# A change to a kernel

A Trainium2 kernel in raw Bass. Each change is traced through the code before it is run; then its result is given, and at the end why.

## The inputs

From the reference program:

~~~python
D_MODEL = 1024
BATCH = 1
SEQ = 512
DEPTH = 1
SB_HEADS = 8
SB_HEAD_DIM = 64
SB_WIDTH = SB_HEADS * SB_HEAD_DIM
Q_BLOCK = 128
CONV_GROUPS = 8
CONV_GROUP_DIM = 64
CONV_WIDTH = CONV_GROUPS * CONV_GROUP_DIM
CONV_KSIZE = 3
N_BRANCHES = 2
N_GROUPS = 4
EXPERTS_PER_GROUP = 8
N_EXPERTS = N_GROUPS * EXPERTS_PER_GROUP
TOP_K_IN_GROUP = 2
D_EXPERT = 256
NORM_EPS = 1e-6
IN_SIZES = (SB_WIDTH, SB_WIDTH, SB_WIDTH, CONV_WIDTH, CONV_WIDTH, CONV_WIDTH, D_MODEL, D_MODEL)
IN_PROJ_WIDTH = sum(IN_SIZES)
IN_SPLITS = tuple(int(s) for s in np.cumsum(IN_SIZES)[:-1])
GRID_W = 64
CTX_LEN = 256
EPS = 1e-6
N_HEADS = 8
N_KV_HEADS = 2
HEAD_DIM = 64
AXIS_ROPE_DIM = HEAD_DIM // 2
ROPE_THETA = 10000.0
HY_DIM = D_MODEL // 2
HY_ORDER = 2
HY_SHORT = 3
HY_EMB_BANDS = 16
HY_EMB_DIM = 1 + 2 * HY_EMB_BANDS
HY_FFN = 64
HY_FAST_DECAY = 0.3
HY_SLOW_DECAY = 1.5
HY_TARGET = 1e-2
Q_DIM = N_HEADS * HEAD_DIM
KV_DIM = N_KV_HEADS * HEAD_DIM
HY_COLS = (HY_ORDER + 1) * HY_DIM
def setup_inputs(seed=0):
    out = dict(first_inputs(seed))
    for name, value in second_inputs(seed + 1).items():
        if name != "x":
            out[name + "_2"] = value
    return out
def setup_inputs(seed=0):
    import zlib
    import numpy as np
    out = dict(_drawn_inputs(seed))
    spreads = {}
    factors = {'k_norm_g': 3.023,
     'b_router_group': 3.774,
     'b_router_expert': 2.779,
     'ctx_2': 3.385,
     'ada_b_2': 2.683,
     'norm_mix_g_2': 6.455,
     'norm_ffn_g_2': 28.336,
     'q_norm_g_2': 36.821,
     'k_norm_g_2': 38.227,
     'hy_conv_b_2': 6.514,
     'hf_b1_2': 7.449,
     'hf_b2_2': 6.213,
     'hf_b3_2': 4.853,
     'hf_freq_2': 8.0,
     'final_norm_g_2': 7.887}
    for name, (base, spread) in spreads.items():
        noise = np.random.default_rng([zlib.crc32(name.encode()), seed]).standard_normal(out[name].shape)
        drawn = base * np.exp(spread * noise) if base else spread * noise
        out[name] = __import__('jax').numpy.asarray(drawn.astype(out[name].dtype))
    for name, factor in factors.items():
        out[name] = (out[name] * factor).astype(out[name].dtype)
    return out
~~~

## The kernel

This version passes the check below. Parts that the changes do not touch are left out, as marked.

~~~python
import math
import numpy as np
import concourse.bass as bass
from concourse import mybir
S = 512
D = 1024
EPS = 1e-6
BIG = 1.0e30
PCOLS = {}
_n = 0
for _name, _w in [("g1", 8), ("gf1", 8), ("qg1", 1), ("kg1", 1), ("cw", 12), ("rb", 36), ("ab", 48),
                  ("g2", 8), ("gf2", 8), ("gfin", 8), ("qg2", 1), ("kg2", 1), ("hcw", 36), ("hcb", 12),
                  ("hb1", 1), ("hb2", 1), ("hb3", 1), ("hfr", 1), ("cc", 16)]:
    PCOLS[_name] = (_n, _n + _w)
    _n += _w
PTOTAL = _n
CNAMES = ["ident", "ones", "blk", "linc", "smask", "nmask", "iota", "rot"]
class Engine:
    def __init__(self, sem):
        self.sem, self.n, self.items, self.seen = sem, 0, [], {}
    def wait(self, *toks):
        for t in toks:
            if t is None:
                continue
            if isinstance(t, list):
                self.wait(*t)
                continue
            sem, val = t
            if self.seen.get(id(sem), 0) < val:
                self.seen[id(sem)] = val
                self.items.append((None, sem, val))
    def do(self, fn, *after, sig=True):
        self.wait(*after)
        if not sig:
            self.items.append((fn, None, 0))
            return None
        self.n += 1
        self.items.append((fn, self.sem, 1))
        return (self.sem, self.n)
    def last(self):
        return (self.sem, self.n) if self.n else None
    def run(self, eng):
        for fn, sem, val in self.items:
            if fn is None:
                eng.wait_ge(sem, val)
            else:
                ins = fn()
                if sem is not None:
                    ins.then_inc(sem, val)
class Counter:
    def __init__(self, sem):
        self.sem, self.n = sem, 0
class Place:
    def __init__(self, ap, sem=None):
        self.ap, self.free, self.counter = ap, [], Counter(sem)
class Pool:
    def __init__(self, places):
        self.q = list(places)
    def get(self):
        return self.q.pop(0)
    def put(self, place, *toks):
        place.free = list(toks)
        self.q.append(place)
def program(nc, A, out):
    f32 = mybir.dt.float32
    u32 = mybir.dt.uint32
    bf16 = mybir.dt.bfloat16
    f32r = mybir.dt.float32r
    ALU = mybir.AluOpType
    ACT = mybir.ActivationFunctionType
    AX = mybir.AxisListType
    from contextlib import ExitStack
    ctx = ExitStack()
    with ctx:
        def sb(name, cols, dt=f32, stack=None, side=None):
            return (stack or ctx).enter_context(nc.sbuf_tensor(name, [128, cols], dt, side=side))
        early, ring = ExitStack(), ExitStack()
        def sem(name):
            return ctx.enter_context(nc.semaphore(name))
        def dsem(name):
            return Counter(sem(name))
        v, a, t = nc.vector, nc.scalar, nc.tensor
        PE, DVE, SC, GP, SP = (Engine(sem(n)) for n in ("s_pe", "s_dve", "s_act", "s_pool", "s_sp"))
        def dma(queue, eng, counter, dst, src, *after):
            counter.n += 16
            sem_ = counter.sem
            queue.wait(*after)
            queue.items.append((lambda: eng.dma_start(dst, src), sem_, 16))
            return (sem_, counter.n)
        def dma_call(queue, counter, call, *after):
            counter.n += 16
            queue.wait(*after)
            queue.items.append((call, counter.sem, 16))
            return (counter.sem, counter.n)
        X = sb("X", 8 * S)[:, :].rearrange("p (k n) -> p k n", k=8)
        NSLOT = 4
        slots = Pool([Place(sb(f"W{i}", 4096, f32, ring, "right")[:, :], sem(f"s_w{i}")) for i in range(NSLOT)])
        NA = 46
        TMP = sb("tmp", 5 * S)
        CST = sb("cst", len(CNAMES) * 128)
        PAR = sb("par", PTOTAL)
        MODS = sb("mods", 136)
        TID = sb("tid", 4, u32)
        H = sb("H", 8 * S, f32, early)[:, :].rearrange("p (k n) -> p k n", k=8)
        arena = sb("arena", NA * S, f32, early)
        area = [NA, arena]
        banks = Pool([Place(ctx.enter_context(nc.psum_tensor(f"P{i}", [128, 512], f32))[:, :]) for i in range(8)])
        Wd = nc.dram_tensor("w_scratch", [16, 128, 128 * 32], f32).ap()
        NT = 39
        Hd = nc.dram_tensor("h_rows", [S, D], f32).ap()
        Ad = nc.dram_tensor("a_scratch", [32, 128, 4 * S], f32).ap()
        Yd = nc.dram_tensor("y_rows", [128 * NT, D], f32).ap()
        def reg(at, n):
            assert at + n <= area[0]
            return area[1][:, at * S:(at + n) * S]
        def tiles(at, n):
            return reg(at, n).rearrange("p (k n) -> p k n", k=n)
        def cst(name):
            i = CNAMES.index(name)
            return CST[:, i * 128:(i + 1) * 128]
        def par(name, i=None):
            lo, hi = PCOLS[name]
            return PAR[:, lo:hi] if i is None else PAR[:, lo + i:lo + i + 1]
        ident, ones, blk = cst("ident"), cst("ones"), cst("blk")
        tmp = [TMP[:, i * S:(i + 1) * S] for i in range(5)]
        def tt(out_, in0, in1, op, *after):
            return DVE.do(lambda: v.tensor_tensor(out=out_, in0=in0, in1=in1, op=op), *after)
        def ts(out_, in0, s1, s2, op0, op1, *after):
            if op1 is None:
                return DVE.do(lambda: v.tensor_scalar(out=out_, in0=in0, scalar1=s1, scalar2=None, op0=op0), *after)
            return DVE.do(lambda: v.tensor_scalar(out=out_, in0=in0, scalar1=s1, scalar2=s2, op0=op0, op1=op1), *after)
        def stt(out_, in0, s, in1, op0, op1, *after):
            return DVE.do(lambda: v.scalar_tensor_tensor(out=out_, in0=in0, scalar=s, in1=in1, op0=op0, op1=op1), *after)
        def vcopy(out_, in_, *after):
            return DVE.do(lambda: v.tensor_copy(out_, in_), *after)
        def act(out_, in_, fn, *after, bias=None, scale=None, acc=None):
            kw = {}
            if bias is not None:
                kw["bias"] = bias
            if scale is not None:
                kw["scale"] = scale
            if acc is not None:
                kw["accum_out"] = acc
            return SC.do(lambda: a.activation(out_, in_, fn, **kw), *after)
        def mms(out_, pairs, *after, start=True, stop=True):
            PE.wait(*after)
            n = len(pairs)
            tok = None
            for i, (l, r, *ready) in enumerate(pairs):
                PE.wait(*ready)
                st, sp = start and i == 0, stop and i == n - 1
                tok = PE.do(lambda l=l, r=r, st=st, sp=sp: t.matmul(out_, l, r, start=st, stop=sp), sig=i == n - 1)
            return tok
        def transpose(out_, in_, *after, sig=True):
            return PE.do(lambda: t.transpose(out_, in_, ident), *after, sig=sig)
        MUL, ADD, SUB = ALU.mult, ALU.add, ALU.subtract
        def split(hi, lo, x, *after, on=None):
            t1 = act(hi, x, ACT.Copy, *after)
            if on is GP:
                return GP.do(lambda: nc.gpsimd.tensor_tensor(out=lo, in0=x, in1=hi.bitcast(f32), op=SUB), t1)
            return tt(lo, x, hi.bitcast(f32), SUB, t1)
        def three(wh, wl, xh, xl):
            return [(wh, xh), (wh, xl), (wl, xh)]
        def load(pieces, *after):
            s = slots.get()
            tok = None
            for lo, hi, view, src in pieces:
                dst = s.ap[:, lo:hi]
                if view:
                    dst = view(dst)
                tok = dma(SP, nc.sync, s.counter, dst, src, s.free, *after)
            s.ready = tok
            return s
        k8 = lambda ap: ap.rearrange("p (k n) -> p k n", k=8)
        k4 = lambda ap: ap.rearrange("p (k n) -> p k n", k=4)
        k2 = lambda ap: ap.rearrange("p (k n) -> p k n", k=2)
        def load_cols(w, lo, hi):
            n = hi - lo
            return load([(0, 8 * n, k8, w[:, lo:hi].rearrange("(k p) n -> p k n", p=128))])
        def load_half(w):
            return load([(0, 4096, k4, w.rearrange("(k p) n -> p k n", p=128))])
# ... lines 182 to 188 left out
        for e in (PE, DVE, SC, GP):
            e.wait(t_c, t_p)
        last_r = [None]
        def factor(srcs, lhs, inv, n, *after, each=None):
            b = banks.get()
            PE.wait(b.free)
            sq_free = factor_sq
            tok = None
# ... lines 197 to 212 left out
        def norm(src, gain, each):
            r, tr = factor([src[:, k, :] for k in range(8)], ones, 1.0 / D, S, each=each)
            toks = []
            for k in range(8):
                toks.append(stt(H[:, k, :], src[:, k, :], gain(k), r, MUL, MUL, tr))
            last_r[0] = toks[-1]
            return toks
        def proj(slot, c, h_tok, width=512):
            b = banks.get()
            w = slot.ap[:, 0:8 * width].rearrange("p (k n) -> p k n", k=8)
            tok = mms(b.ap, [(w[:, k, c * 128:(c + 1) * 128], H[:, k, :], h_tok[k]) for k in range(8)], b.free, slot.ready)
            return b, tok
        def drain(gen):
            for _ in gen:
                pass
        def mixed(*gens):
            gens = list(gens)
            while gens:
                for g in list(gens):
                    try:
                        yield next(g)
                    except StopIteration:
                        gens.remove(g)
        def mix(*gens):
            drain(mixed(*gens))
        def beside(main, other, n):
            k = 0
            for _ in main:
                k += n
                while k >= 1:
                    k -= 1
                    next(other, None)
        t_h = norm(X, lambda k: par("g1", k), t_x)
        Q, K, V, AT = tiles(0, 4), tiles(4, 4), tiles(8, 4), tiles(12, 4)
        CB, CC, CU = tiles(16, 4), tiles(20, 4), tiles(24, 4)
        GA, GB = tiles(28, 8), tiles(36, 8)
        w_in = A["w_in"]
        def head_norm(dst, t0, gain):
            r, tr = factor([dst], blk, 1.0 / 64, S, t0)
            t1 = stt(dst, dst, gain, r, MUL, MUL, tr)
            last_r[0] = t1
            return t1
        t_q, t_k, t_v = [None] * 4, [None] * 4, [None] * 4
        def project_qkv():
            raw_q, raw_k = [None] * 4, [None] * 4
            for which, dst, raw_ in ((0, Q, raw_q), (1, K, raw_k)):
                s = load_cols(w_in, which * 512, which * 512 + 512)
                for c in range(4):
                    b, tok = proj(s, c, t_h)
                    raw_[c] = act(dst[:, c, :], b.ap, ACT.Copy, tok)
                    banks.put(b, raw_[c])
                    if which:
                        t_q[c] = head_norm(Q[:, c, :], raw_q[c], par("qg1", 0))
                slots.put(s, tok)
            s = load_cols(w_in, 1024, 1536)
            w = k8(s.ap)
            for c in range(4):
                b = banks.get()
                tok = mms(b.ap, [(H[:, k, c * 128:(c + 1) * 128], w[:, k, :]) for k in range(8)], b.free, s.ready, t_h)
                t_v[c] = act(V[:, c, :], b.ap, ACT.Copy, tok)
                banks.put(b, t_v[c])
                t_k[c] = head_norm(K[:, c, :], raw_k[c], par("kg1", 0))
            slots.put(s, tok)
        project_qkv()
        MOD, SCC = MODS[:, 0:96].rearrange("p (k n) -> p k n", n=2), MODS[:, 96:112].rearrange("p (k n) -> p k n", n=2)
        G2, GF2 = MODS[:, 112:128], MODS[:, 128:136]
        ft = [sb(f"ft{i}", S, f32, early)[:, :] for i in range(2)]
        t_g2 = None
        def ada():
# ... lines 282 to 285 left out
            for i in range(12):
# ... lines 287 to 289 left out
                for x in range(2):
                    t1 = ts(ft[x], w[:, 0, :], SCC[:, 0, x:x + 1], None, MUL, None, s.ready, t_sc, red[x])
                    for k in range(1, 8):
                        t1 = stt(ft[x], w[:, k, :], SCC[:, k, x:x + 1], ft[x], MUL, ADD, t1)
                        if k == 4:
                            yield
                    end.append(t1)
                    yield
                    b = banks.get()
                    tok = mms(b.ap, [(ones, ft[x])], b.free, t1)
                    f4 = ft[x].rearrange("p (c n) -> p c n", c=4)
                    t2 = tt(f4, b.ap.rearrange("p (c n) -> p c n", c=4), eye, MUL, tok)
                    banks.put(b, t2)
                    red[x] = DVE.do(lambda i=i, x=x, f4=f4: v.tensor_reduce(out=MOD[:, 4 * i:4 * i + 4, x:x + 1].rearrange("p k n -> p (k n)"),
                                                                  in_=f4, axis=AX.X, op=ADD), t2)
                slots.put(s, end)
            t_mod = tt(MOD, MOD, par("ab").unsqueeze(2).broadcast_to([128, 48, 2]), ADD, red)
            for w in range(2):
                t_g2 = stt(G2[:, 8 * w:8 * w + 8], MOD[:, 8:16, w], 1.0, par("g2"), ADD, MUL, t_mod)
            t_g2 = stt(GF2, MOD[:, 32:40, 0], 1.0, par("gf2"), ADD, MUL, t_mod, t_g2)
        OFF = [0, 512, 896, 1152]
        ZB = [reg(36, 10)[:, 0:1280], reg(36, 10)[:, 1280:2560]]
        EB = [reg(36, 10)[:, 2560:3840], reg(36, 10)[:, 3840:5120]]
        pv_tok = [None] * 8
        t_at = [None] * 8
        in_free = [None] * 8
        def attention():
            for h in range(8):
                j, po = h // 2, 64 * (h % 2)
                Z, E = ZB[h % 2], EB[h % 2]
                tz = None
                for i in range(4):
                    n = 512 - 128 * i
                    b = banks.get()
                    tok = mms(b.ap[:, 0:n], [(K[po:po + 64, j, i * 128:(i + 1) * 128], Q[po:po + 64, j, i * 128:512])],
                              b.free, t_q[j], t_k[j])
                    tz = act(Z[:, OFF[i]:OFF[i] + n], b.ap[:, 0:n], ACT.Copy, tok, pv_tok[h - 2] if h >= 2 else None, scale=0.125)
                    banks.put(b, tz)
                t1 = act(E, Z, ACT.Abs, tz, in_free[h - 2] if h >= 2 else None)
                t2 = act(E, E, ACT.Exp, t1, scale=-1.0)
                t3 = act(E, E, ACT.Ln, t2, bias=1.0)
                t4 = stt(E, Z, 0.0, E, ALU.max, ADD, t3)
                for i in range(4):
                    d = E[:, OFF[i]:OFF[i] + 128]
                    t5 = tt(d, d, cst("smask"), MUL, t4)
                yield
                te = None
                for i in range(4):
                    n = 512 - 128 * i
                    b = banks.get()
                    PE.wait(b.free, t5)
                    for jj in range(i, 4):
                        l = cst("linc") if jj == i else ones
                        o = (jj - i) * 128
                        tok = PE.do(lambda b=b, l=l, o=o, jj=jj, i=i, n=n, E=E: t.matmul(
                            b.ap[:, o:n], l, E[:, OFF[jj]:OFF[jj] + 512 - 128 * jj], start=jj == i, stop=jj == 3),
                            sig=jj == 3)
                    z = Z[:, OFF[i]:OFF[i] + n]
                    t6 = tt(z, z, b.ap[:, 0:n], SUB, tok, tz)
                    banks.put(b, t6)
                    t7 = tt(z[:, 0:128], z[:, 0:128], cst("nmask"), ADD, t6)
                in_free[h] = tok
                te = act(Z, Z, ACT.Exp, t7)
                yield
                b = banks.get()
                PE.wait(b.free, te, t_v)
                for i in range(4):
                    tok = PE.do(lambda i=i, b=b, Z=Z, h=h, po=po: t.matmul(
                        b.ap[po:po + 64, 128 * i:512], V[:, i, h * 64:(h + 1) * 64],
                        Z[:, OFF[i]:OFF[i] + 512 - 128 * i], start=i == 0, stop=i == 3), sig=i == 3)
                pv_tok[h] = tok
                t_at[h] = act(AT[po:po + 64, j, :], b.ap[po:po + 64, :], ACT.Copy, tok)
                banks.put(b, t_at[h])
                yield
        t_cv = [None] * 4
        t_ga = [None] * 8
        def conv_gates():
            t_cb, t_cc = [None] * 4, [None] * 4
            for dst, lo, toks in ((CB, 1536, t_cb), (CC, 2048, t_cc)):
                s = load_cols(w_in, lo, lo + 512)
                for c in range(4):
                    b, tok = proj(s, c, t_h)
                    toks[c] = act(dst[:, c, :], b.ap, ACT.Copy, tok)
                    banks.put(b, toks[c])
                    yield
                slots.put(s, tok)
            s = load_cols(w_in, 2560, 3072)
            for c in range(4):
# ... lines 378 to 383 left out
                t3 = stt(y[:, 1:S], cu[:, 0:S - 1], cw(1), y[:, 1:S], MUL, ADD, t2)
                t4 = stt(y[:, 2:S], cu[:, 0:S - 2], cw(0), y[:, 2:S], MUL, ADD, t3)
                t_cv[c] = tt(y, y, CB[:, c, :], MUL, t4, t_cb[c])
                yield
            slots.put(s, tok)
            for half in range(2):
                s = load_cols(w_in, 3072 + half * 512, 3584 + half * 512)
# ... lines 391 to 399 left out
        t_gb = [None] * 8
        def gates(dst, w, lo, toks, *after):
            for half in range(2):
                s = load_cols(w, lo + half * 512, lo + half * 512 + 512)
                for c in range(4):
                    b, tok = proj(s, c, t_h)
                    i = half * 4 + c
                    toks[i] = act(dst[:, i, :], b.ap, ACT.Sigmoid, tok, *after)
                    banks.put(b, toks[i])
                    yield
                slots.put(s, tok)
# ... lines 411 to 427 left out
        def out_proj(w, M, t_m, add):
            toks = []
            for half in range(2):
                s = load_cols(w, half * 512, half * 512 + 512)
                wv = k8(s.ap)
                for c in range(4):
                    b = banks.get()
                    tok = mms(b.ap, [(wv[:, k, c * 128:(c + 1) * 128], M[:, k, :], t_m[k]) for k in range(8)], b.free, s.ready)
                    toks.append(add(half * 4 + c, b, tok))
                    banks.put(b, toks[-1])
                slots.put(s, tok)
            return toks
# ... lines 440 to 443 left out
        def small(n):
            base[0] += n
            return scr[:, base[0] - n:base[0]]
        WR = small(8 * 36).rearrange("p (k n) -> p k n", k=8)
# ... lines 448 to 453 left out
        LG = small(4 * 36).rearrange("p (k n) -> p k n", k=4)
# ... lines 455 to 458 left out
        t1 = DVE.do(lambda: v.memset(L8, -BIG), t_lg)
        t_l8 = vcopy(L8[:, :, 0:4], LG[:, :, 0:4], t1)
        M8, E8, V8, WI, NM, SM, EX, ND, W0, W1, OG, I8f, J8f = (
            small(32).rearrange("p (k n) -> p k n", k=4) for _ in range(13))
        UI = small(32).bitcast(u32).rearrange("p (k n) -> p k n", k=4)
        UJ = small(32).bitcast(u32).rearrange("p (k n) -> p k n", k=4)
        iota = cst("iota")
        R4 = range(4)
        def each(f, *after):
            return [f(q) for q in R4]
        ta = [DVE.do(lambda q=q: v.max(M8[:, q, :], L8[:, q, :]), t_l8) for q in R4]
        tb = [DVE.do(lambda q=q: v.max_index(UI[:, q, :], M8[:, q, :], L8[:, q, :]), ta[q]) for q in R4]
        tc = vcopy(I8f, UI, tb)
        td = ts(NM, M8, -1.0, None, MUL, None, ta)
        tex = [act(EX[:, q, 0:4], L8[:, q, 0:4], ACT.Exp, td, bias=NM[:, q, 0:1], acc=SM[:, q, 0:1]) for q in R4]
# ... lines 474 to 479 left out
        tb = [DVE.do(lambda q=q: v.max_index(UJ[:, q, :], V8[:, q, :], E8[:, q, :]), ta[q]) for q in R4]
        tc = vcopy(J8f, UJ, tb)
        td = tt(ND[:, :, 0:1], V8[:, :, 1:2], V8[:, :, 0:1], SUB, ta)
        te = act(ND[:, :, 1:2], ND[:, :, 0:1], ACT.Exp, td)
# ... lines 484 to 490 left out
        OHK = [small(128).rearrange("p (k n) -> p k n", k=4) for _ in range(2)]
# ... lines 492 to 495 left out
                tko.append(ts(eq[:, q, :], iota[:, 0:8], src[:, q, :], None, ALU.is_equal, None, ti))
        tkk = []
        for kk in range(2):
            for q in R4:
                for g in range(4):
                    tkk.append(ts(OHK[kk][:, q, 8 * g:8 * g + 8], (W0, W1)[kk][:, q, :], OG[:, q, g:g + 1], None, MUL, None, tko))
        WK = small(8).rearrange("p (k q) -> p k q", k=2)
        twk = [tt(WK[:, kk, :], ND[:, :, 3 + kk], SM[:, :, 1], MUL, tgw, th) for kk in range(2)]
        MI = small(128).rearrange("p (k n) -> p k n", k=4)
        tmi = tt(MI, OHK[0], OHK[1], ADD, tkk)
        b = banks.get()
        PE.wait(b.free)
        for q in R4:
            mms(b.ap[:, q * 32:(q + 1) * 32], [(ones, MI[:, qq, :]) for qq in range(q)] + [(cst("smask"), MI[:, q, :])], tmi)
        tok = mms(b.ap[:, 128:160], [(ones, MI[:, qq, :]) for qq in R4])
        RK, NE = small(128).rearrange("p (k n) -> p k n", k=4), small(32)
        OVF, CUM, AA, SL, TL, PO, IX = small(32), small(32), *(small(128).rearrange("p (k n) -> p k n", k=4) for _ in range(5))
        t1 = vcopy(RK, b.ap[:, 0:128].rearrange("p (k n) -> p k n", k=4), tok)
        t2 = vcopy(NE, b.ap[:, 128:160], tok)
        banks.put(b, t1, t2)
        t3 = ts(OVF, NE, 128.5, None, ALU.is_gt, None, t2)
        t3 = stt(OVF, NE, 256.5, OVF, ALU.is_gt, ADD, t3)
        t3 = stt(OVF, NE, 384.5, OVF, ALU.is_gt, ADD, t3)
        t4 = DVE.do(lambda: v.tensor_tensor_scan(out=CUM, data0=ones[:, 0:32], data1=OVF, initial=0.0, op0=MUL, op1=ADD), t3)
        EI = small(7 * 32).rearrange("p (o n) -> p o n", o=7)
        EF, EU = small(8), small(8).bitcast(u32)
        t5 = tt(EI, CUM.unsqueeze(1).broadcast_to([128, 7, 32]), iota[:, 0:7].unsqueeze(2).broadcast_to([128, 7, 32]), ALU.is_le, t4)
        t5 = DVE.do(lambda: v.tensor_reduce(out=EF[:, 0:7], in_=EI, axis=AX.X, op=ADD), t5)
        t5 = ts(EF[:, 0:7], EF[:, 0:7], 31.0, None, ALU.min, None, t5)
        t_ei = vcopy(EU[:, 0:7], EF[:, 0:7], t5)
        t6 = ts(AA, RK, 127.5, None, ALU.is_gt, None, t1)
        t7 = ts(IX, RK, 127.5, None, ALU.is_gt, None, t1)
        t6 = stt(AA, RK, 255.5, AA, ALU.is_gt, ADD, t6)
        t6 = stt(AA, RK, 383.5, AA, ALU.is_gt, ADD, t6)
        t8 = stt(SL, AA, -128.0, RK, MUL, ADD, t6)
        t9 = tt(CUM, CUM, OVF, SUB, t5)
        t9 = stt(CUM, CUM, 31.0, iota[:, 0:32], ADD, SUB, t9)
        t9 = tt(TL, AA, CUM.unsqueeze(1).broadcast_to([128, 4, 32]), ADD, t9)
        t9 = tt(TL, TL, IX, MUL, t9, t7)
        t9 = tt(TL, TL, iota[:, 0:32].unsqueeze(1).broadcast_to([128, 4, 32]), ADD, t9)
        PF, PU = small(24), small(8).bitcast(u32)
        tmpk = AA
        tl = t9
        for n_, (kk, src) in enumerate(((0, SL), (1, SL), (0, TL), (1, TL))):
            tl = tt(tmpk, OHK[kk], src, MUL, tl, t8)
            tl = DVE.do(lambda n_=n_: v.tensor_reduce(out=PF[:, 4 * n_:4 * n_ + 4], in_=tmpk, axis=AX.X, op=ADD), tl)
        tl = stt(PF[:, 16:24], PF[:, 8:16], 128.0, PF[:, 0:8], MUL, ADD, tl)
        t_pu = vcopy(PU, PF[:, 16:24], tl)
        LST = small(40).bitcast(u32)[:, 0:NT]
        OS = tiles(16, 2).rearrange("p k (j n) -> p (k j) n", n=128)
        OT = reg(18, 1)[:, 0:320].rearrange("p (k n) -> p k n", k=8)
        d_g = dsem("d_g")
        TIF = small(4)
        t_tf = vcopy(TIF, TID[:, :], t_tid, t_pu)
        los = []
        for n_ in range(8):
            kk, q = n_ // 4, n_ % 4
            los.append(ts(OS[:, n_, :], iota, PF[:, 4 * kk + q:4 * kk + q + 1], None, ALU.is_equal, None, t_pu))
            los.append(ts(OT[:, n_, 0:NT], iota[:, 0:NT], PF[:, 8 + 4 * kk + q:9 + 4 * kk + q], TIF[:, q:q + 1], ALU.is_equal, MUL, t_tf))
        b = banks.get()
        tok = mms(b.ap[:, 0:NT], [(OS[:, n_, :], OT[:, n_, 0:NT]) for n_ in range(8)], b.free, los)
        t_lst = vcopy(LST, b.ap[:, 0:NT], tok)
        banks.put(b, t_lst)
        assert base[0] <= 8 * S
        HT = tiles(8, 8).rearrange("p (q c) n -> p q (c n)", q=4)
        d_ht = dsem("d_ht")
        for q in R4:
            tcp = []
            for c in range(2):
                b = banks.get()
                PE.wait(b.free)
                for i in range(4):
                    tok = transpose(b.ap[:, i * 128:(i + 1) * 128], H[:, 4 * c + i, q * 128:(q + 1) * 128], t_h, sig=i == 3)
                tcp.append(act(HT[:, q, c * 512:(c + 1) * 512], b.ap, ACT.Copy, tok))
                banks.put(b, tcp[-1])
            t_hd = dma(SC, nc.scalar, d_ht, Hd[q * 128:(q + 1) * 128, :], HT[:, q, :], tcp)
        GX = Pool([Place(reg(16 + 2 * i, 2), sem(f"s_gx{i}")) for i in range(3)])
        XTP = Pool([Place(reg(22 + 2 * i, 2).rearrange("p (k n) -> p k n", k=8)) for i in range(2)])
        SGP = Pool([Place(reg(26 + i, 1)) for i in range(2)])
        AVP = Pool([Place(reg(28 + i, 1)[:, 0:256].rearrange("p (k n) -> p k n", k=2)) for i in range(2)])
        YSP = Pool([Place(reg(30 + 2 * i, 2), sem(f"s_ys{i}")) for i in range(3)])
        eid = {}
        def expert(name, e):
            if e < 32:
                return lambda: A[name][e]
            return lambda: A[name][bass.ds(eid[e], 1)].rearrange("a d f -> (a d) f")
        def load_expert(i):
            if i >= 32:
                SP.wait(t_ei)
                def read():
                    eid[i] = nc.sync.value_load(EU[0:1, i - 32:i - 31], min_val=0, max_val=31)
                SP.items.append((read, None, 0))
            s = slots.get()
            for lo, name in ((0, "w_gate"), (256, "w_up")):
                src = expert(name, i)
                s.ready = dma_call(SP, s.counter, lambda s=s, lo=lo, src=src: nc.sync.dma_start(
                    k8(s.ap)[:, :, lo:lo + 256], src().rearrange("(k p) n -> p k n", p=128)), s.free)
            return s
        def load_down(i):
            s = slots.get()
            n = 2 if i < 31 else 1
            for j in range(n):
                src = expert("w_down", i + j)
                s.ready = dma_call(SP, s.counter, lambda s=s, j=j, src=src: nc.sync.dma_start(
                    s.ap[:, 2048 * j:2048 * j + 2048].rearrange("p (k n) -> p k n", k=2), src().rearrange("(k p) n -> p k n", p=128)), s.free)
            return s
        def tile_in(i):
            g = GX.get()
            tg = dma_call(GP, g.counter, lambda g=g, i=i: nc.gpsimd.indirect_dma_start(
                out=g.ap, out_offset=None, in_=Hd, in_offset=bass.IndirectOffsetOnAxis(ap=LST[:, i:i + 1], axis=0)),
                g.free, t_lst, t_hd)
            x = XTP.get()
            toks = []
            for c in range(2):
                b = banks.get()
                PE.wait(b.free, tg)
                for k in range(4):
                    tok = transpose(b.ap[:, k * 128:(k + 1) * 128], g.ap[:, (4 * c + k) * 128:(4 * c + k + 1) * 128], sig=k == 3)
                bv = b.ap.rearrange("p (k n) -> p k n", k=4)
                if c:
                    toks.append(vcopy(x.ap[:, 4 * c:4 * c + 4, :], bv, tok, x.free))
                else:
                    toks.append(act(x.ap[:, 4 * c:4 * c + 4, :], bv, ACT.Copy, tok, x.free))
                banks.put(b, toks[-1])
            GX.put(g, tok)
            return x, toks
        def tile_up(i, x, ready):
            s = load_expert(i)
            w = k8(s.ap)
            b = banks.get()
            tok = mms(b.ap, [(x.ap[:, k, :], w[:, k, :]) for k in range(8)], b.free, s.ready, ready)
            slots.put(s, tok)
            XTP.put(x, tok)
            g = SGP.get()
            t1 = act(g.ap[:, 0:256], b.ap[:, 0:256], ACT.Silu, tok, g.free)
            t2 = tt(g.ap[:, 256:512], g.ap[:, 0:256], b.ap[:, 256:512], MUL, t1, g.free)
            banks.put(b, t2)
            return g, t2
        def tile_mid(g, t2):
            b = banks.get()
            PE.wait(b.free, t2)
            for k in range(2):
                tok = transpose(b.ap[:, k * 128:(k + 1) * 128], g.ap[:, 256 + k * 128:384 + k * 128], sig=k == 1)
            SGP.put(g, tok)
            av = AVP.get()
            t3 = vcopy(av.ap, b.ap[:, 0:256].rearrange("p (k n) -> p k n", k=2), tok, av.free)
            banks.put(b, t3)
            return av, t3
        def tile_down(i, av, t3):
            if i >= 32 or i % 2 == 0:
                down[0] = load_down(i)
            s = down[0]
            o = 2048 * (i % 2) if i < 32 else 0
            w = s.ap[:, o:o + 2048].rearrange("p (k n) -> p k n", k=2)
            y = YSP.get()
            toks = []
            for c in range(2):
                b = banks.get()
                tok = mms(b.ap, [(av.ap[:, k, :], w[:, k, c * 512:(c + 1) * 512]) for k in range(2)], b.free, s.ready, t3)
                if c:
                    toks.append(vcopy(y.ap[:, 512:1024], b.ap, tok, y.free))
                else:
                    toks.append(act(y.ap[:, 0:512], b.ap, ACT.Copy, tok, y.free))
                banks.put(b, toks[-1])
            AVP.put(av, tok)
            if i >= 31 or i % 2 == 1:
                slots.put(s, tok)
            ty = dma(SC, nc.scalar, y.counter, Yd[i * 128:(i + 1) * 128, :], y.ap, toks)
            YSP.put(y, ty)
            return ty
        down = [None]
        ins = {0: tile_in(0), 1: tile_in(1)}
        ups = {0: tile_up(0, *ins.pop(0))}
        for i in range(NT):
            if i + 2 < NT:
                ins[i + 2] = tile_in(i + 2)
            mid = tile_mid(*ups.pop(i))
            if i + 1 < NT:
                ups[i + 1] = tile_up(i + 1, *ins.pop(i + 1))
            tile_down(i, *mid)
        t_yd = [p_.free for p_ in YSP.q]
        def combine():
            nonlocal t_x
            for q in R4:
                g0, g1 = GX.get(), GX.get()
                for kk, g in ((0, g0), (1, g1)):
                    g.ready = dma_call(GP, g.counter, lambda g=g, kk=kk, q=q: nc.gpsimd.indirect_dma_start(
                        out=g.ap, out_offset=None, in_=Yd, in_offset=bass.IndirectOffsetOnAxis(ap=PU[:, 4 * kk + q:4 * kk + q + 1], axis=0)),
                        g.free, t_yd, t_pu)
                t1 = ts(g0.ap, g0.ap, WK[:, 0, q:q + 1], None, MUL, None, g0.ready, twk)
                t2 = stt(g0.ap, g1.ap, WK[:, 1, q:q + 1], g0.ap, MUL, ADD, t1, g1.ready)
                GX.put(g1, t2)
                for c in range(2):
                    b = banks.get()
                    PE.wait(b.free, t2)
                    for k in range(4):
                        tok = transpose(b.ap[:, k * 128:(k + 1) * 128], g0.ap[:, (4 * c + k) * 128:(4 * c + k + 1) * 128], sig=k == 3)
                    xs = X[:, 4 * c:4 * c + 4, q * 128:(q + 1) * 128]
                    t_x = tt(xs, xs, b.ap.rearrange("p (k n) -> p k n", k=4), ADD, tok)
                    banks.put(b, t_x)
                GX.put(g0, tok)
                yield
        def modulated(src, dst, n, gain, shift, *after, each=None):
            r, tr = factor([src[:, k, :] for k in range(8)], ones, 1.0 / D, n, *after, each=each)
            toks = []
            for k in range(8):
                t1 = stt(dst[:, k, :], src[:, k, :], gain(k), r, MUL, MUL, tr)
                toks.append(act(dst[:, k, :], dst[:, k, :], ACT.Identity, t1, bias=shift(k)))
            last_r[0] = t1
            return toks
        t_moe = [PE.last(), DVE.last(), SC.last(), t_yd]
        CX = HC = reg(38, 4).rearrange("p (k n) -> p k n", k=8)
        w2 = A["w_in_2"]
        KK = reg(0, 2)[:, 0:768]
        VV = reg(2, 2)[:, 0:768].rearrange("p (k n) -> p k n", n=128)
        QQ = tiles(38, 4)
        COS, SIN = reg(44, 1), reg(45, 1)
        t_kk = t_vv = hc_free = t_cs = None
        t_qq = [None] * 4
        def keys_queries():
            nonlocal t_h, t_kk, t_vv, hc_free, t_cs
            t_h = modulated(X, H, S, lambda k: G2[:, k:k + 1], lambda k: MOD[:, k, 0:1], t_x, t_g2)
            d_cx = dsem("d_cx")
            t_cx = dma(SC, nc.scalar, d_cx, CX, A["ctx"].rearrange("(k p) n -> p k n", p=128), t_moe)
            yield
            t_hc = modulated(CX, HC, 256, lambda k: G2[:, 8 + k:9 + k], lambda k: MOD[:, k, 1:2], t_cx, t_g2)
            yield
            d_cs = dsem("d_cs")
            dma(SC, nc.scalar, d_cs, COS, A["rope"][0], t_moe)
            t_cs = dma(SC, nc.scalar, d_cs, SIN, A["rope"][1], t_moe)
            s = load_cols(w2, 4096, 4352)
            w = s.ap[:, 0:2048].rearrange("p (k n) -> p k n", k=8)
            def head_norm2(dst, b, tok, n, gain, rope):
                t0 = act(dst, b.ap[:, 0:n], ACT.Copy, tok, t_x, hc_free)
                banks.put(b, t0)
                r, tr = factor([dst], blk, 1.0 / 64, n, t0)
# ... lines 732 to 753 left out
            b2 = banks.get()
            PE.wait(b.free, b2.free)
            for c in range(4):
                tok = mms(b.ap[:, c * 128:(c + 1) * 128], [(H[:, k, c * 128:(c + 1) * 128], w[:, k, 128:256]) for k in range(8)])
# ... lines 758 to 771 left out
        KF = tiles(4, 18)
        SB_, DB_ = tiles(22, 4), tiles(26, 4)
        HM = reg(37, 1)
        FW = reg(30, 6)
        ZF, FW1, FW2, FW3, FW4, SKB = FW[:, 0:512], FW[:, 512:576], FW[:, 576:640], FW[:, 640:704], FW[:, 768:2816], None
        SKB = reg(42, 2)
# ... lines 778 to 786 left out
        FC, FS = k4(s_f1.ap[:, 0:2048]), k4(s_f1.ap[:, 2048:4096])
        FST, DEC = k4(s_f2.ap[:, 0:2048]), k4(s_f2.ap[:, 2048:4096])
        f_last = t_moe
        MAGIC = 12582912.0
# ... lines 791 to 796 left out
        def filters():
# ... lines 798 to 817 left out
            for o in range(2):
# ... lines 819 to 833 left out
                b = banks.get()
                PE.wait(b.free)
                nn = 0
                for c in range(4):
# ... lines 838 to 887 left out
        def chain(*gens):
            for g in gens:
                yield from g
        mix(chain(combine(), keys_queries()), filters())
        VF, X1 = tiles(22, 4), tiles(26, 4)
        UT, YC, YS = tiles(30, 4), tiles(34, 4), tiles(42, 4)
        def short(dst, c, tile, b, tok, *after):
            w = lambda j: par("hcw", j * 12 + c)
            raw = tmp[c % 2]
            t0 = act(raw, b.ap, ACT.Copy, tok, factor_sq[c % 2])
            banks.put(b, t0)
            t1 = ts(dst, raw, w(1), par("hcb", c), MUL, ADD, t0, *after)
            t2 = stt(dst[:, 1:S], raw[:, 0:S - 1], w(0), dst[:, 1:S], MUL, ADD, t1)
            t3 = stt(dst[:, 0:S - 1], raw[:, 1:S], w(2), dst[:, 0:S - 1], MUL, ADD, t2)
            factor_sq[c % 2] = t3
            return t3
        def hy_part(dst, i, *after):
            s = load_cols(w2, i * 512, i * 512 + 512)
            toks = []
            for c in range(4):
                b, tok = proj(s, c, t_h)
                toks.append(short(dst[:, c, :], i * 4 + c, c, b, tok, *after))
            slots.put(s, tok)
            return toks
        def to_tokens(dst, src, ready, *after):
            toks = []
            for q in range(4):
                b = banks.get()
                PE.wait(b.free, ready)
                for c in range(4):
                    tok = transpose(b.ap[:, c * 128:(c + 1) * 128], src[:, c, q * 128:(q + 1) * 128], sig=c == 3)
                toks.append(act(dst[:, q, :], b.ap, ACT.Copy, tok, *after))
                banks.put(b, toks[-1])
            return toks, tok
# ... lines 922 to 958 left out
        HY = X1
# ... lines 960 to 989 left out
        PR = [reg(10, 2)[:, 0:768], reg(12, 2)[:, 0:768]]
        PT = reg(4, 6).rearrange("p (k n) -> p k n", k=6)
        STT = reg(42, 1)
        t_a2 = [None] * 8
        def attention2():
# ... lines 995 to 999 left out
            for it in range(33):
                if it < 32:
# ... lines 1002 to 1007 left out
                    ba, bb = banks.get(), banks.get()
                    PE.wait(ba.free, bb.free)
                    t0 = mms(ba.ap, [(lq, KK[po:po + 64, 0:512])], t_qq[j], t_kk)
                    t1 = mms(bb.ap[:, 0:256], [(lq, KK[po:po + 64, 512:768])])
# ... lines 1012 to 1023 left out
                if it:
# ... lines 1025 to 1027 left out
                    ba, bb = banks.get(), banks.get()
                    PE.wait(ba.free, bb.free, scaled[it - 1])
                    for i in range(6):
                        o = (ba, bb)[i // 4].ap[:, (i % 4) * 128:(i % 4) * 128 + 128]
# ... lines 1032 to 1052 left out
        HR = [sb(f"hr{i}", 8 * S, f32r, None, "right")[:, :].rearrange("p (k n) -> p k n", k=8) for i in range(2)]
        raw = Pool([Place(sb(f"raw{i}", 2048, f32, None, "right")[:, :], sem(f"s_rw{i}")) for i in range(3)])
        for p_ in raw.q:
# ... lines 1056 to 1060 left out
        GTMP = Pool([Place(sb(f"gt{i}", S)[:, :], sem(f"s_gt{i}")) for i in range(4)])
        for p_ in parts.q + GTMP.q:
            p_.free = [t_early]
        window = ExitStack()
        WA = sb("window", 39 * S, f32, window)
        area[0:2] = [39, WA]
        def load_split(src, k, on=None):
            r = raw.get()
            tok = dma(SP, nc.sync, r.counter, r.ap.rearrange("p (k n) -> p k n", k=k), src, r.free)
            s = parts.get()
            s.ready = split(s.ap[0], s.ap[1], r.ap, tok, s.free, on=on)
            raw.put(r, s.ready)
            return s, [x.rearrange("p (k n) -> p k n", k=k) for x in s.ap]
        SPILL, RATIO = 24, (0.7, 0.6)
# ... lines 1075 to 1085 left out
        for n_, c in enumerate(sequence):
# ... lines 1087 to 1106 left out
        def from_features(s, wh, wl, j):
            b = banks.get()
            js = slice(j * 128, (j + 1) * 128)
            return b, mms(b.ap, [(*p, t_hr[k]) for k in range(8)
                                 for p in three(wh[:, k, js], wl[:, k, js], HR[0][:, k, :], HR[1][:, k, :])], b.free, s.ready)
        QP = tiles(0, 16)
        t_qp = [None] * 16
        KEY = TMP[:, 0:2048].rearrange("p (i n) -> p i n", i=16)
# ... lines 1115 to 1124 left out
        EQ = reg(24, 4).rearrange("p (h k j) -> p h k j", h=8, k=16)
        SMALL = reg(28, 6)
        VAL = SMALL[:, 0:256].rearrange("p (i k) -> p i k", i=16)
        IDX = SMALL[:, 256:512].bitcast(u32).rearrange("p (i k) -> p i k", i=16)
        IDF = SMALL[:, 512:768].rearrange("p (i k) -> p i k", i=16)
        BST = SMALL[:, 768:896].rearrange("p (h k) -> p h k", h=8)
        POS = SMALL[:, 896:1024].bitcast(u32).rearrange("p (h k) -> p h k", h=8)
        PHI = SMALL[:, 1024:1152].bitcast(u32).rearrange("p (h k) -> p h k", h=8)
        PLO = SMALL[:, 1152:1280].bitcast(u32).rearrange("p (h k) -> p h k", h=8)
        PHF = SMALL[:, 1280:1408].rearrange("p (h k) -> p h k", h=8)
        PLF = SMALL[:, 1408:1536].rearrange("p (h k) -> p h k", h=8)
        I1 = SMALL[:, 1536:1664].rearrange("p (h k) -> p h k", h=8)
        I2 = SMALL[:, 1664:1792].rearrange("p (h k) -> p h k", h=8)
        GW = SMALL[:, 1792:1920].rearrange("p (h k) -> p h k", h=8)
        GS = SMALL[:, 1920:1928]
        GR = SMALL[:, 1928:1936]
        I1T, I2T = (reg(34, 1).bitcast(bf16)[:, i * 512:(i + 1) * 512] for i in range(2))
        GT = [reg(35, 2).bitcast(bf16)[:, i * 512:(i + 1) * 512] for i in range(3)]
        IT = [I1, I2, GW]
        iota16 = iota[:, 0:16].unsqueeze(1).broadcast_to([128, 128, 16])
        t_it = []
        def best_pairs():
            t_s_free = t_early
            t_tr_free = None
            for q in range(4):
                t_sc = []
                for g in range(4):
                    b = banks.get()
                    PE.wait(b.free, t_key)
                    for i in range(4):
                        ii = g * 4 + i
                        tok = mms(b.ap[:, i * 128:(i + 1) * 128], [(QP[:, ii, q * 128:(q + 1) * 128], KEY[:, ii, :])], t_qp[ii])
                    t_sc.append(act(SC1[:, g * 4:g * 4 + 4, :], b.ap.rearrange("p (i n) -> p i n", i=4), ACT.Copy, tok, t_s_free))
                    banks.put(b, t_sc[-1])
                def top16(n, src, alt, val, idx, ready, *after):
                    steps = [lambda i: v.max(val(i)[:, 0:8], src(i)),
                             lambda i: v.max_index(idx(i)[:, 0:8], val(i)[:, 0:8], src(i)),
# ... lines 1162 to 1172 left out
                    return before[-1]
                DVE.wait(DVE.last())
                t1 = yield from top16(16, lambda i: SC1[:, i, :], lambda i: SC2[:, i, :], lambda i: VAL[:, i, :], lambda i: IDX[:, i, :], t_sc)
                t2 = vcopy(IDF, IDX, t1)
# ... lines 1177 to 1206 left out
                b = banks.get()
                PE.wait(b.free, t9, u5)
                for i, src in enumerate(IT):
                    tok = transpose(b.ap[:, i * 128:(i + 1) * 128], src.rearrange("p h k -> p (h k)"), sig=i == 2)
# ... lines 1211 to 1222 left out
        WS = [reg(0, 8), reg(8, 8)]
        OB = [[reg(16 + 8 * r, 8).bitcast(bf16)[:, 2048 * i:2048 * i + 2048].rearrange("p (i t) -> p i t", t=16) for i in range(4)]
              for r in range(2)]
        O1 = reg(32, 2).bitcast(bf16)[:, 0:2048].rearrange("p (i t) -> p i t", t=16)
        IOX = reg(37, 2).bitcast(bf16)[:, 0:2048].rearrange("p (i t) -> p i t", t=16)
        d_ws = [dsem("d_ws0"), dsem("d_ws1")]
        t_w = []
        def weights():
# ... lines 1231 to 1233 left out
            for g in range(32):
# ... lines 1235 to 1244 left out
                for f in range(4):
                    b = banks.get()
                    PE.wait(b.free, c1, c3)
                    for i in range(4):
                        n = f * 4 + i
# ... lines 1250 to 1281 left out
        GE = [[sb(f"ge{i}{p}", 4 * S, f32r)[:, :].rearrange("p (k n) -> p k n", k=4) for p in range(2)] for i in range(2)]
        Y = sb("y", 8 * S)[:, :].rearrange("p (k n) -> p k n", k=8)
        wring = Pool([Place(sb(f"wr{i}", 4 * S)[:, :], sem(f"s_wr{i}")) for i in range(2)])
        GIN = Pool([Place(sb(f"gin{i}", 4 * S)[:, :].rearrange("p (k n) -> p k n", k=4), sem(f"s_gin{i}")) for i in range(2)])
        for p_ in wring.q + GIN.q:
# ... lines 1287 to 1337 left out
        for n_ in range(32):
# ... lines 1339 to 1343 left out
        for k in range(8):
            t1 = stt(Y[:, k, :], X[:, k, :], par("gfin", k), r, MUL, MUL, tr)
            t_o = dma(SP, nc.sync, d_o, out[k * 128:(k + 1) * 128, :], Y[:, k, :], t1)
        SP.wait(t_o)
        block = ctx.enter_context(nc.Block())
        @block.sync
        def _(eng):
            SP.run(eng)
        @block.gpsimd
        def _(eng):
            GP.run(eng)
        @block.scalar
        def _(eng):
            SC.run(eng)
        @block.vector
        def _(eng):
            DVE.run(eng)
        @block.tensor
        def _(eng):
            PE.run(eng)
def constants():
# ... lines 1365 to 1403 left out
    def cols(x):
        return np.asarray(x).reshape(-1, 128).T
    def twice(x):
        return np.concatenate([x, x]).reshape(128, 1)
    def pad(x):
        return np.concatenate([x, x]).reshape(128, 1)
# ... lines 1410 to 1440 left out
def kernel(**inputs):
# ... lines 1442 to 1447 left out
    for name, x in arrays.items():
        feeds[f"in_{name}"] = x
        A[name] = nc.dram_tensor(f"in_{name}", x.shape, mybir.dt.from_np(x.dtype), kind="ExternalInput").ap()
    out = nc.dram_tensor("out_0", (D, S), mybir.dt.float32, kind="ExternalOutput").ap()
# ... lines 1452 to 1455 left out
~~~

## The check

Each version is built for the chip and then run in the instruction-level simulator with its race detector on. The run must end, and the outputs must be finite and agree with the reference within bounds. A version can fail by a data race, a semaphore race, a deadlock, NaN or inf, wrong values, a read of memory that it has not written, or a refusal by the build. The simulator fills memory that was never written with NaN and refuses most reads of bytes that still belong to an earlier tile. The race detector takes semaphore waits and drains, with what follows from them, as order. Queue order serves between TensorE's matmuls and transposes, except in the row-tile case below; on another engine it does not order a compute instruction's write after an earlier compute instruction's read, whatever the distance. It also counts as data races, when nothing orders them, two engines on one PSUM bank and 32-partition quadrant, reads included; two matmuls from different row tiles of one tiling mode into one bank and quadrant; and two Pool instructions in which different Q7 cores both read or both write the same 16 partitions, the cores being counted from each operand's start partition. A wait on an engine's compute instruction covers its earlier compute instructions. Most reads of SBUF or PSUM bytes last written under another tensor's name are refused, padding included.

## Change 1, to the kernel above

~~~diff
--- before.py
+++ after.py
@@ -39,9 +39,20 @@
         return (self.sem, self.n)
     def last(self):
         return (self.sem, self.n) if self.n else None
-    def run(self, eng):
-        for fn, sem, val in self.items:
-            if fn is None:
+    def enter(self, sem):
+        self.outer = (self.sem, self.n, self.items, self.seen)
+        self.sem, self.n, self.items, self.seen = sem, 0, [], dict(self.seen)
+    def leave(self, count):
+        inner = self.items
+        self.sem, self.n, self.items, self.seen = self.outer
+        self.items.append((inner, count, 0))
+    def run(self, eng, items=None):
+        for fn, sem, val in self.items if items is None else items:
+            if isinstance(fn, list):
+                n = eng.value_load(sem, min_val=0, max_val=7)
+                with eng.If(n > 0):
+                    self.run(eng, fn)
+            elif fn is None:
                 eng.wait_ge(sem, val)
             else:
                 ins = fn()
@@ -101,6 +112,7 @@
         PAR = sb("par", PTOTAL)
         MODS = sb("mods", 136)
         TID = sb("tid", 4, u32)
+        NX = sb("nx", 1, u32)
         H = sb("H", 8 * S, f32, early)[:, :].rearrange("p (k n) -> p k n", k=8)
         arena = sb("arena", NA * S, f32, early)
         area = [NA, arena]
@@ -313,6 +325,10 @@
         pv_tok = [None] * 8
         t_at = [None] * 8
         in_free = [None] * 8
+        t_z = DVE.do(lambda: v.memset(reg(36, 2), 0.0))
+        d_z = dsem("d_z")
+        for i in range(32, NT):
+            t_zd = dma(GP, nc.gpsimd, d_z, Yd[i * 128:(i + 1) * 128, :], reg(36, 2), t_z)
         def attention():
             for h in range(8):
                 j, po = h // 2, 64 * (h % 2)
@@ -323,7 +339,7 @@
                     b = banks.get()
                     tok = mms(b.ap[:, 0:n], [(K[po:po + 64, j, i * 128:(i + 1) * 128], Q[po:po + 64, j, i * 128:512])],
                               b.free, t_q[j], t_k[j])
-                    tz = act(Z[:, OFF[i]:OFF[i] + n], b.ap[:, 0:n], ACT.Copy, tok, pv_tok[h - 2] if h >= 2 else None, scale=0.125)
+                    tz = act(Z[:, OFF[i]:OFF[i] + n], b.ap[:, 0:n], ACT.Copy, tok, pv_tok[h - 2] if h >= 2 else t_zd, scale=0.125)
                     banks.put(b, tz)
                 t1 = act(E, Z, ACT.Abs, tz, in_free[h - 2] if h >= 2 else None)
                 t2 = act(E, E, ACT.Exp, t1, scale=-1.0)
@@ -517,6 +533,7 @@
         t3 = stt(OVF, NE, 256.5, OVF, ALU.is_gt, ADD, t3)
         t3 = stt(OVF, NE, 384.5, OVF, ALU.is_gt, ADD, t3)
         t4 = DVE.do(lambda: v.tensor_tensor_scan(out=CUM, data0=ones[:, 0:32], data1=OVF, initial=0.0, op0=MUL, op1=ADD), t3)
+        t_nx = vcopy(NX[:, 0:1], CUM[:, 31:32], t4)
         EI = small(7 * 32).rearrange("p (o n) -> p o n", o=7)
         EF, EU = small(8), small(8).bitcast(u32)
         t5 = tt(EI, CUM.unsqueeze(1).broadcast_to([128, 7, 32]), iota[:, 0:7].unsqueeze(2).broadcast_to([128, 7, 32]), ALU.is_le, t4)
@@ -664,15 +681,40 @@
             YSP.put(y, ty)
             return ty
         down = [None]
-        ins = {0: tile_in(0), 1: tile_in(1)}
-        ups = {0: tile_up(0, *ins.pop(0))}
-        for i in range(NT):
-            if i + 2 < NT:
-                ins[i + 2] = tile_in(i + 2)
-            mid = tile_mid(*ups.pop(i))
-            if i + 1 < NT:
-                ups[i + 1] = tile_up(i + 1, *ins.pop(i + 1))
-            tile_down(i, *mid)
+        def run_tiles(lo, hi):
+            ins = {lo: tile_in(lo), lo + 1: tile_in(lo + 1)}
+            ups = {lo: tile_up(lo, *ins.pop(lo))}
+            for i in range(lo, hi):
+                if i + 2 < hi:
+                    ins[i + 2] = tile_in(i + 2)
+                mid = tile_mid(*ups.pop(i))
+                if i + 1 < hi:
+                    ups[i + 1] = tile_up(i + 1, *ins.pop(i + 1))
+                tile_down(i, *mid)
+        run_tiles(0, 32)
+        engines = (PE, DVE, SC, GP, SP)
+        pools = (banks, slots, GX, XTP, SGP, AVP, YSP)
+        kept = [(p_, list(p_.q), [(x, x.free, x.counter) for x in p_.q]) for p_ in pools]
+        inner_sems = []
+        SC.wait(t_zd)
+        for e in engines:
+            e.wait(t_nx)
+            inner_sems.append(sem(f"s_more{len(inner_sems)}"))
+            e.enter(inner_sems[-1])
+        counters = []
+        for pool, prefix in ((slots, "w"), (GX, "gx"), (YSP, "ys")):
+            for n_, x in enumerate(pool.q):
+                x.counter = Counter(sem(f"s_more_{prefix}{n_}"))
+                counters.append(x.counter)
+        run_tiles(32, NT)
+        ends = [e.last() for e in engines] + [(x.sem, x.n) for x in counters if x.n]
+        for e in engines:
+            e.wait(ends)
+            e.leave(NX[0:1, 0:1])
+        for pool, q, places in kept:
+            pool.q = q
+            for x, free, counter in places:
+                x.free, x.counter = free, counter
         t_yd = [p_.free for p_ in YSP.q]
         def combine():
             nonlocal t_x
~~~

### Trace

1. Hunks in order.
 - `Engine`: adds `enter`, `leave` and a recursive `run` that turns a list item into `value_load` plus `eng.If(n > 0)`.
 - Memory: `NX`, [128, 1] uint32, in SBUF.
 - Before attention: a DVE memset of `reg(36, 2)` and seven GpSimd DMAs that zero `Yd` rows 32*128 to 39*128, on semaphore `d_z`.
 - Attention: heads 0 and 1 wait `t_zd` in place of nothing.
 - Routing: `t_nx` copies `CUM[:, 31:32]` into `NX`.
 - Expert loop: split into `run_tiles(0, 32)` and a conditional `run_tiles(32, NT)` with new engine and DMA semaphores, followed by restored pools.

2. Space for `NX`.
 - X 16384, four slots 65536, TMP 10240, CST 4096, PAR 208*4 = 832, MODS 544, TID 16, H 16384, arena 46*2048 = 94208, `ft` 4096. The total is 212336 bytes.
 - The Trainium skill's SBUF page gives about 208 KiB usable. That leaves about 500 bytes, and `NX` needs 4, or a few tens if padded.
 - If nothing is padded, later tensors start 4 bytes further on. That is still a multiple of the fp32 element size, so alignment holds.

3. The zero fill: does the unwaited memset hit live bytes?
 - `reg(36, 2)` is arena columns 18432 to 19455. Earlier printed arena writers are Q, K and V at tiles 0 to 11; the norm writes H.
 - The memset has no earlier reader or writer among the printed lines. The source shape [128, 1024] matches 128 rows of `Yd`.
 - Each DMA waits `t_z`. `d_z` climbs to 7*16 = 112, and `t_zd` is kept from the last trip, so the only wait is for 112. No partial count is waited on, so seven DMAs sharing one semaphore is harmless.

4. Who overwrites `reg(36, 2)` next?
 - `ZB[0]` is columns 0 to 1279 of the same region, written by ScalarE at h = 0. Its act now waits `t_zd`, so the DMA reads have landed. Trips i = 1 to 3 skip the wait through `seen`, but sit behind it on the same queue's sequencer.
 - `ZB[1]` starts at 1280 and `EB` at 2560, outside the 1024 zeroed columns.
 - For h = 2 the `pv_tok` wait is unchanged. The DVE and PE users of Z follow `tz`. This overlap is closed by `pv_tok[h - 2] if h >= 2 else t_zd`.

5. `t_nx` against the later rewrite of `CUM`.
 - `t_nx` reads `CUM` after `t4`. Later `t9 = tt(CUM, CUM, OVF, SUB, t5)` writes it, and DVE queue order would not order that write after the read.
 - `t5` at that point is the `ALU.min` instruction, which has a higher DVE number than `t_nx`. A wait on it covers `t_nx`. Ordered.
 - The value is the inclusive scan's last entry, a small integer, exact as uint32. 512 tokens give 1024 pairs and an expert holds at most 512, so the number of overflow tiles is at most 6 (two full experts, 3 each), inside `max_val=7`.
 - `NX` is written on all partitions by one copy and never again. Each engine runs `e.wait(t_nx)` before `e.enter`, so that wait is in the outer list before the load.

6. First half by hand.
 - `run_tiles(0, 32)`: i = 0 fetches input 2, does mid 0, up 1, down 0.
 - At i = 15 the odd half of the slot from i = 14 is used and the slot is put back.
 - At i = 30 no input is fetched, `tile_up(31)` runs, and `load_down(30)` takes experts 30 and 31 since 30 < 31.
 - At i = 31, `tile_down` uses offset 2048 and puts the slot. Nothing taken by this loop is outstanding: every XTP, SGP, AVP, GX, YSP place and bank has been put.

7. The snapshot: `kept` holds each queue order and each place's `free` and `counter`.
 - `put` replaces `place.free` with a new list, so saved lists are not mutated. Counters for slots, GX and YSP are replaced by new ones from zero; the outer counter's `n` stays unchanged.
 - After the block, `pool.q = q` and `x.free, x.counter = free, counter` restore everything. The other pools have no DMA counter in use.

8. Inside the branch.
 - `enter` copies `seen`, so waits already made outside are rightly skipped; outer tokens not yet seen are waited inside. New instructions increment only `s_more*` semaphores, which nothing outside increments or waits on.
 - Tile 32: SP waits `t_ei`, runs `read()`, which sets `eid[32]`, then loads gate and up (16 + 16 = 32 on the slot's new semaphore); `load_down(32)` has n = 1 and uses the same `eid`, later in the same list.
 - Tile 35 does the same with other slots, reusing places only after `s.free`. At i = 38 no further input or up is made.
 - Recursive `run` handles waits and callables as before, and `read` has `sem` None.

9. Could the two paths break an outer wait?
 - If not taken, every engine skips its own list on the same `NX` word, and restored tokens refer only to increments outside the branch. No wait can starve.
 - If taken, each engine ends with `e.wait(ends)`. `ends` holds the last numbered instruction of PE, DVE and ScalarE and the full count of every used DMA counter; GpSimd and SP give None, which `wait` skips, and their DMAs are in the counters.
 - Unsignalled PE work precedes a signalled matmul or transpose. So any later access to banks, slots or arena follows all the inner accesses, though the restored `free` tokens are older.

10. `Yd` ordering.
 - Inner stores of rows 32 to 38 overwrite the zeros: `SC.wait(t_zd)`, already met on that queue in attention, precedes them.
 - `combine` gathers on GpSimd after `t_yd`, the last stores of tiles 29, 30 and 31 through three places with cumulative counters, so all 32 are covered. Those stores were issued by ScalarE after its `t_zd` wait, so the zero fill is ordered too.
 - Stores made in the branch are covered for GpSimd by `ends`. If the branch is skipped, no pair has an overflow slot, so `PU` names only rows of tiles 0 to 31.

11. Legality and counts.
 - Fifteen branch semaphores and `d_z` make sixteen more, against the 256 on the core, of which some are reserved. The printed creations stay below that.
 - `value_load` on SP is used by the passing code. On the other four engines, and for `eng.If`, the Trainium skill does not say; no printed line contradicts it.
 - `t_moe` uses outer `last()` values, correct after `leave`.

12. Weighing.
 - No data race, starved wait or wrong row emerges. The riskiest new access is reuse of banks and arena places after the branch with older `free` tokens; `e.wait(ends)` on every engine closes it.
 - The remaining doubt is whether the builder accepts a per-engine branch on all five engines. The forecast is a pass.

Verdict before the run: it passes the check (chance of passing: 80 in 100).

### Result

The version failed with a data race.

~~~text
RaceCondition: Single-core race (core 0)
WRITE(window) without proper synchronization with prior op READ(W3) which is PE instruction #117, but this WRITE is only synchronized with PE instructions through #112.
Prior Instruction I-9866 :  PE Matmult wait:S[s_w3]>=16 out=[dt.float32@P1_set:[[512, 128], [1, 512]]] in=[dt.float32@H_set:[[4096, 128], [1, 512]], dt.float32@W3_set:[[4096, 128], [1, 128]]] start_tensor_calc=True stop_tensor_calc=False tile_size=(128, 128) tile_position=(0, 0) 
Current Instruction I-4136 : DVE Memset out=[dt.float32@window_set+18432:[[19968, 128], [1, 1024]]] mode=Const constant=0  update:S[s_dve]++1
~~~

## Trying a fix

The message sets a DVE memset of `window`, I-4136, against PE matmul I-9866, which reads `W3`; the matmul is PE instruction #117, and the memset is ordered only behind PE through #112. The memset offset 18432 is 36 * 512 and the row length 19968 is 39 * 512, so its target is `reg(36, 2)` of `WA`. `DVE.do` keeps the lambda until `DVE.run`, after `area[0:2] = [39, WA]`; 36 + 2 also passes the assert. The new line `t_z = DVE.do(lambda: v.memset(reg(36, 2), 0.0))` therefore zeroes `window`, over slot `W3` still in use. The seven DMAs evaluate their `reg(36, 2)` at once and would read unwritten `arena`. A repair can fix the view while `area` still names `arena`; an added wait would leave the wrong target. No other printed lambda calls `reg` or `tiles`.

~~~diff
--- before.py
+++ after.py
@@ -326,5 +326,6 @@
         t_at = [None] * 8
         in_free = [None] * 8
-        t_z = DVE.do(lambda: v.memset(reg(36, 2), 0.0))
+        ZROWS = reg(36, 2)
+        t_z = DVE.do(lambda: v.memset(ZROWS, 0.0))
         d_z = dsem("d_z")
         for i in range(32, NT):
~~~

`ZROWS` is bound while `area` names `arena`, so the memset no longer touches `window` or `W3`, and the DMAs read the zeros they wait for through `t_z`. Heads 0 and 1 already wait `t_zd` before `ZB[0]` overwrites them. No space or semaphore is added. The build evidently accepted the branches, since the simulator ran. The remaining risk is a fault at the branch itself, which the early stop may have hidden; `ends` appears to order its accesses. Chance of passing: 83 in 100.

The patched version passed the check.

The pass confirms that binding the view early removes the race and that nothing it hid fails the check; the patched version was not run on a chip. The patch cures the fault: the memset now fills what the seven DMAs read. It adds no wait and gives up no part of the change. The run does not show whether the branch was taken. The printed code shows no other place to mend.

## Why change 1 failed

The rule comes from Python, and the code shows it: a lambda body runs when the lambda is called, while the arguments of an ordinary call are evaluated at once. Before the change, helpers such as `tt` and `act` received finished views, so their lambdas never looked at `area`.

A chip would meet the fault too: the emitted address is wrong on any machine. Zeros may land in a weight slot in use, and the overflow rows of `Yd` receive whatever the arena held (not run).

The trace in hindsight. Step 3 went wrong. It says `reg(36, 2)` "is arena columns 18432 to 19455" and that the memset has no earlier reader or writer; the columns are right for the DMAs, not for the memset. It assumed that the call is evaluated where it is written, although it stands inside a lambda that `run` reaches with `ins = fn()` at the end. Its "Each DMA waits `t_z`" is true, but that wait did not make the DMA source written.

Step 4 inherits the error for the memset, though its account of the DMA reads and `ZB[0]` stands, and the patched version relies on it.

Step 2 adds up correctly, and the failure has nothing to do with space. Step 5's "at most 6" overflow tiles is false, though it played no part here: seven experts with 129 pairs each take 903 of the 1024 pairs and give 7, which is still inside `max_val=7`. Step 12's "No data race" fell with step 3, and its choice of riskiest access, the reuse after the branch, missed the memset.

To carry over. When a change adds a deferred instruction (`do(lambda: ...)`) whose body reads mutable state, directly or through a helper as `reg` reads `area`, find when the lambda runs and whether that state is reassigned before then.
